# A change to a kernel

A Trainium2 kernel in raw Bass. Each change is traced through the code before it is run; then its result is given, and at the end why.

## The inputs

From the reference program:

~~~python
D_MODEL = 1024
BATCH = 1
SEQ = 256
DEPTH = 2
N_HEADS = 16
HEAD_DIM = D_MODEL // N_HEADS
ROPE_THETA = 10000.0
NORM_EPS = 1e-6
PLE_DIM = 256
N_MIXERS = 2
N_MOBA_LAYERS = (DEPTH + 1) // 2
N_NSA_LAYERS = DEPTH // 2
NEG_INF = -1e30
FORCE_SCORE = 1e30
MOBA_BLOCK = 256
MOBA_TOPK = 3
MOBA_Q_CHUNK = 16
MOBA_IN = 4 * D_MODEL
NSA_KV_GROUPS = 4
NSA_HEADS_PER_GROUP = N_HEADS // NSA_KV_GROUPS
NSA_KV_DIM = NSA_KV_GROUPS * HEAD_DIM
NSA_N_BRANCH = 3
CMP_LEN = 32
CMP_STRIDE = 16
CMP_HIDDEN = 4 * HEAD_DIM
SEL_BLOCK = 64
SEL_TOPN = 16
WINDOW = 512
NSA_Q_CHUNK = 64
NSA_IN = D_MODEL + 2 * NSA_N_BRANCH * NSA_KV_DIM + NSA_N_BRANCH * N_HEADS + D_MODEL
N_MEM = 256
RMS_EPS = 1e-6
MAX_POS_OFFSET = 1024
MASK_VALUE = -1e30
SSM_GROUPS = 32
SSM_GROUP_CH = 16
SSM_WIDTH = SSM_GROUPS * SSM_GROUP_CH
SSM_STATE = 64
MLA_HEADS = 8
MLA_Q_RANK = 512
MLA_KV_RANK = 256
MLA_NOPE = 64
MLA_ROPE = 32
MLA_V = 64
MLA_WIDTH = MLA_HEADS * MLA_V
Q_BLOCK = 128
HG_HEADS = 4
HG_DK = 128
def setup_inputs(seed=0):
    out = dict(first_inputs(seed))
    for name, value in second_inputs(seed + 1).items():
        if name != "x":
            out[name + "_2"] = value
    return out
def setup_inputs(seed=0):
    import zlib
    import numpy as np
    out = dict(_drawn_inputs(seed))
    spreads = {}
    factors = {'norm_gain': 8.0,
     'moba_q_gain': 8.0,
     'moba_k_gain': 8.0,
     'nsa_q_gain': 8.0,
     'nsa_k_gain': 8.0,
     'nsa_cmp_pe': 3.075,
     'ple_gate_gain': 64.0,
     'ssm_lam_re_2': 64.0,
     'ssm_lam_im_2': 32.344,
     'ssm_b_re_2': 44.424,
     'ssm_b_im_2': 44.496,
     'ssm_c_re_2': 45.224,
     'ssm_c_im_2': 45.072,
     'ssm_log_step_2': 33.856,
     'mla_q_norm_2': 8.0,
     'mla_kv_norm_2': 6.324,
     'hg_lb_2': 21.792,
     'hg_g_norm_2': 22.144,
     'norm_cross_2': 8.0,
     'norm_mem_2': 6.224,
     'ssm_d_2': 8.0,
     'ssm_w_glu_2': 8.0,
     'norm_ffn_2': 8.0,
     'ffn_w_gate_up_2': 3.691,
     'ffn_w_down_2': 3.707}
    for name, (base, spread) in spreads.items():
        noise = np.random.default_rng([zlib.crc32(name.encode()), seed]).standard_normal(out[name].shape)
        drawn = base * np.exp(spread * noise) if base else spread * noise
        out[name] = __import__('jax').numpy.asarray(drawn.astype(out[name].dtype))
    for name, factor in factors.items():
        out[name] = (out[name] * factor).astype(out[name].dtype)
    return out
~~~

## The kernel

This version passes the check below. Parts that the changes do not touch are left out, as marked.

~~~python
from contextlib import ExitStack
import numpy as np
import concourse.bass as bass
from concourse import mybir
from concourse.alu_op_type import AluOpType as ALU
F32 = mybir.dt.float32
F32R = mybir.dt.float32r
I32 = mybir.dt.int32
I8 = mybir.dt.int8
ACT = mybir.ActivationFunctionType
AX = mybir.AxisListType
P = 128
D = 1024
T = 256
TT = T // P
KD = D // P
# ... lines 17 to 19 left out
RING = 6
UNIT = 2048
BANKS = 8
# ... lines 23 to 25 left out
H, HD = 16, 64
KV = 4
# ... lines 28 to 38 left out
V1 = dict(norm0=0, norm1=8, ple0=16, ple1=24, pe=32)
V2 = dict(mix=0, cross=8, mem=16, ffn=24, q=32, kv=36, lb0=38, lb1=42, hgn=46, skip=47,
          lam_re=51, lam_im=67, step=96)
class Line:
    def __init__(self, known):
        self.known = known
        self.count, self.base, self.marks = 0, None, {}
        self.layer = known["layer"] if known else 0
    def mark(self, name, in_layer):
        self.marks[name] = (self.count, in_layer)
    def at(self, name, l):
        if not self.known:
            return 1
        value, in_layer = self.known["marks"][name]
        return value + l * self.layer if in_layer else value
# ... lines 54 to 59 left out
class Hand:
    def __init__(self, prog, name, bank_evac):
        self.p, self.line, self.bank_evac = prog, prog.lines[name], bank_evac
        self.l = 0
    def step(self, ins, mark=None):
        self.line.count += 1
        if mark is not None:
            self.line.mark(mark, self.p.in_layer)
    def last(self):
        return self.line.count + self.l * self.line.layer if self.p.in_layer else self.line.count
    def at(self, who, mark):
        return self.p.lines[who].at(mark, self.l)
    def bank(self, key):
        return self.p.groups[key][0]
    def evac_value(self, key):
        bank, value, in_layer = self.p.groups[key]
        return value + self.l * self.p.bank_layer[bank] if in_layer else value
    def evacuations(self, *keys):
        last = {}
        for key in keys:
            bank, value, _ = self.p.groups[key]
            if bank not in last or value > self.p.groups[last[bank]][1]:
                last[bank] = key
        return [(self.bank_evac[bank], self.evac_value(key)) for bank, key in last.items()]
    def evacuated(self, key, ins):
        self.p.evacs[key] = self.p.evacs.get(key, 0) + 1
# ... lines 86 to 113 left out
def weight_plan_layer(A, l):
# ... lines 115 to 143 left out
    for c in range(0, FF, 256):
        out.append(("fg", (8, 256), kview(A["ffn_w_gate_up_2"][l], 0, 8, c, 256)))
        out.append(("fu", (8, 256), kview(A["ffn_w_gate_up_2"][l], 0, 8, FF + c, 256)))
    for c in range(FF // P // 2):
        out.append(("fd", (2, 1024), kview(A["ffn_w_down_2"][l], 2 * c, 2, 0, 1024)))
    while len(out) % RING:
        out.append(None)
    return out
# ... lines 152 to 161 stand in the diff
        n -= RING
    return kind, first, n
def build(nc, A, out, known, looped):
    plan1 = weight_plan_first(A)
    plan2 = [weight_plan_layer(A, l) for l in range(DEPTH)]
    prog = Program(known)
    with ExitStack() as ctx:
        def sb(name, shape, dt=F32):
            return ctx.enter_context(nc.sbuf_tensor(name, shape, dt))
        def sem(name):
            return ctx.enter_context(nc.semaphore(name))
        banks = [ctx.enter_context(nc.psum_tensor(f"bank{i}", [P, 512], F32)) for i in range(BANKS)]
# ... lines 174 to 179 stand in the diff
        act_done = sem("act_done")
        dve_done = sem("dve_done")
        pool_done = sem("pool_done")
        for name in ("pe", "dve", "act", "pool", "sp"):
            prog.lines[name] = Line(known["lines"][name] if known else None)
        ring = sb("ring", [P, RING, UNIT])
        x = sb("x", [P, TT, D])
        xn = sb("xn", [P, TT, D])
        hT = sb("hT", [P, KD, T])
        ident = sb("ident", [P, P])
        causal3 = sb("causal3", [P, 3, P])
# ... lines 191 to 193 left out
        cos_t = sb("cos_t", [P, P])
# ... lines 195 to 200 left out
        rows = sb("rows", [P, P])
        vt = sb("vt", [P, P])
# ... lines 203 to 207 left out
        hs_b = sb("hs_b", [P, 64])
        hs_c = sb("hs_c", [P, 64])
# ... lines 210 to 213 left out
        memn = sb("memn", [P, KD, T])
# ... lines 215 to 237 left out
        qk = take(2, TT, H, HD)
# ... lines 239 to 243 left out
        zs = take(KD, T)
# ... lines 245 to 259 left out
        x2 = vf.rearrange("p t h d -> p (t h d)").rearrange("p (s g t) -> p s g t", s=2, g=KV)
        flat_v = [sc.rearrange("p a b -> p (a b)")[:, 960 * i:960 * (i + 1)].rearrange("p (j n) -> p j n", j=16)
                  for i in range(2)]
        mem_in = zs.rearrange("p k t -> p (k t)").rearrange("p (t d) -> p t d", t=TT)
# ... lines 264 to 336 left out
        def over_arena(name, at, shape):
            with ExitStack() as scope:
                if at:
                    scope.enter_context(nc.sbuf_tensor(f"{name}_starts", [P, at], F32))
                return scope.enter_context(nc.sbuf_tensor(name, shape, F32R))
# ... lines 342 to 367 left out
        def in_layers(e, eng, body, before=lambda: None):
# ... lines 369 to 387 left out
        def _(pe):
# ... lines 389 to 405 left out
            def closed(key, ins):
                e.step(ins.then_inc(pe_done, 1), ("group", key))
            def unit(name):
                plan, n = unit_at["plan"], unit_at["n"]
                unit_at["n"] += 1
                s = n % RING
                got, (nk, ncol), _ = plan[n]
                assert got == name, (got, name, n)
                value = 16 * (unit_at["base"][s] + slot_loads(plan, n))
                pe.wait_ge(unit_ready[s], value + e.l * 16 * unit_at["layer"][s]
                           if prog.in_layer else value)
                return ring[:, s, 0:nk * ncol].rearrange("p (k n) -> p k n", k=nk)
            def unit_used():
                e.line.mark(("unit", unit_at["plan"] is plan1, unit_at["n"] - 1), prog.in_layer)
# ... lines 420 to 423 left out
            def feature_major(key, w, src, nk, m0, nm, evacs=1):
                b = opened(key, evacs)
                for m in range(nm):
                    for k in range(nk):
                        ins = pe.matmul(b[:, m * T:(m + 1) * T], w[:, k, (m0 + m) * P:(m0 + m + 1) * P],
                                        src[:, k, :], start=(k == 0), stop=(k == nk - 1))
                closed(key, ins)
# ... lines 431 to 443 left out
            def norm_pe(n, evacs=2):
                pe.wait_ge(dve_done, e.at("dve", ("xn", n)))
                for j in range(KD // 2):
                    transposes(("nT", n, j), [(256 * i + P * tt, xn[:, tt, (2 * j + i) * P:(2 * j + i + 1) * P])
                                              for i in range(2) for tt in range(TT)], evacs=evacs)
# ... lines 449 to 451 left out
            def units_fm(name, key, src, count):
                for i in range(count):
                    w = unit(name)
                    feature_major((key, i), w, src, 8, 0, 2)
                    unit_used()
# ... lines 457 to 470 left out
            def causal_scores(key, q, k):
                b = opened(key, 1)
                pe.matmul(b[:, 0:P], q[:, 0:P], k[:, 0:P], start=True, stop=True)
                ins = pe.matmul(b[:, P:3 * P], q[:, P:T], k[:, 0:T], start=True, stop=True)
# ... lines 475 to 487 stand in the diff
            for a in range(2):
                pe.wait_ge(dve_done, e.at("dve", ("roped", "m", a)))
                src = qk[:, a, :, :, :].rearrange("p t h d -> p t (h d)")
# ... lines 491 to 524 left out
            def ple_pe(i):
# ... lines 526 to 533 left out
                unit_used()
                norm_pe(("pl", i))
                norm_ready(("pl", i))
                units_tm("gate", ("pg", i), hT, 4)
            pT_in = pT.rearrange("p a b -> p (a b)")[:, 0:2 * T].rearrange("p (k t) -> p k t", k=2)
            ple_pe(0)
            norm_pe("n1")
            norm_ready("n1")
# ... lines 542 to 553 stand in the diff
                ws = [unit("cmp"), unit("cmp")]
                for m in range(2):
                    for j in range(16):
# ... lines 557 to 577 left out
            pe.wait_ge(dve_done, e.at("dve", ("roped", "n", 0)))
# ... lines 579 to 874 left out
        def _(act):
            e = Hand(prog, "act", bank_evac)
            before = [None]
            def norm_act(n, src, ready=()):
                for s_, v_ in e.evacuations(*ready):
                    act.wait_ge(s_, v_)
                if before[0] is not None:
                    act.wait_ge(pe_done, e.at("pe", ("group", ("nT", before[0], KD // 2 - 1))))
                before[0] = n
                for tt in range(TT):
                    ins = act.activation(xn[:, tt, :], src[:, tt, :], ACT.Square, accum_out=st_a[:, 0, tt:tt + 1])
                    e.step(ins.then_inc(act_done, 1), ("sq", n))
                act.wait_ge(dve_done, e.at("dve", ("ms", n)))
                e.step(act.activation(st_c[:, :], st_b[:, :], ACT.Sqrt).then_inc(act_done, 1), ("rt", n))
            def norm_evac_act(n, gain, dst=hT):
                for j in range(0, KD // 2, 2):
                    act.wait_ge(pe_done, e.at("pe", ("group", ("nT", n, j))))
                    b = banks[e.bank(("nT", n, j))]
                    for i in range(2):
                        k, src = 2 * j + i, b[:, T * i:T * (i + 1)]
                        if gain is None:
                            ins = act.activation(dst[:, k, :], src, ACT.Copy)
                        else:
                            ins = act.activation(dst[:, k, :], src, ACT.Copy, scale=vt[:, gain + k:gain + k + 1])
                        e.evacuated(("nT", n, j), ins.then_inc(bank_evac[e.bank(("nT", n, j))], 1))
            def evac(key, dst, cols, func=ACT.Copy, p=P, src=None):
                act.wait_ge(pe_done, e.at("pe", ("group", key)))
                b = banks[e.bank(key)]
                src = b[0:p, 0:cols] if src is None else src(b)
                if len(dst.shape) == 3 and len(src.shape) == 2:
                    src = src.rearrange("p (a b) -> p a b", a=dst.shape[1])
                if len(dst.shape) == 4 and len(src.shape) == 2:
                    src = src.rearrange("p (a b c) -> p a b c", a=dst.shape[1], b=dst.shape[2])
                e.evacuated(key, act.activation(dst, src, func).then_inc(bank_evac[e.bank(key)], 1))
# ... lines 909 to 913 left out
                        copies(i - lag)
            def causal_exps(s, slot, c0):
                for tt, (a, b) in enumerate(((0, P), (P, 3 * P))):
# ... lines 917 to 935 stand in the diff
                evac(("mz", j), zs[:, 2 * j:2 * j + 2, :], 512, ACT.Silu)
            for j in range(4):
                evac(("mT", 0, j), qT[:, 2 * j:2 * j + 2, :], 512)
# ... lines 939 to 945 left out
            def ple_act(i, ready):
# ... lines 947 to 950 left out
                norm_act(("pl", i), x, ready)
                norm_evac_act(("pl", i), V1[f"ple{i}"])
# ... lines 953 to 955 left out
            act.wait_ge(dve_done, e.at("dve", ("x", 0)))
            norm_act("n1", x)
# ... lines 958 to 975 stand in the diff
            evac(("cv", 1), vcf[0:NCMP, :, :], 256, p=NCMP)
            act.wait_ge(dve_done, e.at("dve", ("hms", "kc")))
            e.step(act.activation(hs_c[0:NCMP, 0:4], hs_b[0:NCMP, 0:4], ACT.Sqrt).then_inc(act_done, 1), ("hrt", "kc"))
# ... lines 979 to 1000 left out
            def layer(l):
# ... lines 1002 to 1006 left out
                e.step(act.activation(s5v[:, 0, :], vt[:, V2["step"]:V2["step"] + SB], ACT.Exp).then_inc(act_done, 1), "s_step")
# ... lines 1008 to 1043 left out
                e.step(act.activation(mst[:, 2, :], mst[:, 1, :], ACT.Sqrt).then_inc(act_done, 1), "mla_rt")
# ... lines 1045 to 1075 left out
                def between_levels(n):
                    name, j = BETWEEN_LEVELS[n]
                    if name != "mo2":
                        dst, func = (hv, ACT.Copy) if name == "hi" else (hg, ACT.Silu)
# ... lines 1080 to 1147 left out
        def _(dve):
            e = Hand(prog, "dve", bank_evac)
            tt_, ts_, stt_ = dve.tensor_tensor, dve.tensor_scalar, dve.scalar_tensor_tensor
            def norm_dve(n, src, dst=xn):
                dve.wait_ge(act_done, e.at("act", ("sq", n)))
                e.step(ts_(st_b[:, :], st_a[:, 0, :], 1.0 / D, EPS, ALU.mult, ALU.add).then_inc(dve_done, 1), ("ms", n))
                dve.wait_ge(act_done, e.at("act", ("rt", n)))
                e.step(dve.reciprocal(st_b[:, :], st_c[:, :]).then_inc(dve_done, 1))
                dve.wait_ge(dve_done, e.last())
                for tt in range(TT):
                    e.step(ts_(dst[:, tt, :], src[:, tt, :], st_b[:, tt:tt + 1], None, ALU.mult).then_inc(dve_done, 1), ("xn", n))
            def norm_evac_dve(n, gain, dst=hT):
                for j in range(1, KD // 2, 2):
                    dve.wait_ge(pe_done, e.at("pe", ("group", ("nT", n, j))))
                    b = banks[e.bank(("nT", n, j))]
                    for i in range(2):
                        k, src = 2 * j + i, b[:, T * i:T * (i + 1)]
                        if gain is None:
                            ins = dve.tensor_copy(dst[:, k, :], src)
                        else:
                            ins = ts_(dst[:, k, :], src, vt[:, gain + k:gain + k + 1], None, ALU.mult)
                        e.evacuated(("nT", n, j), ins.then_inc(bank_evac[e.bank(("nT", n, j))], 1))
            def evac(key, dst, cols, p=P, src=None):
                dve.wait_ge(pe_done, e.at("pe", ("group", key)))
                b = banks[e.bank(key)]
                src = b[0:p, 0:cols] if src is None else src(b)
                if len(dst.shape) == 3 and len(src.shape) == 2:
                    src = src.rearrange("p (a b) -> p a b", a=dst.shape[1])
                e.evacuated(key, dve.tensor_copy(dst, src).then_inc(bank_evac[e.bank(key)], 1))
            def reduce_angle(dst, kk, ang, mark):
                e.step(ts_(kk, ang, 1.0 / (2 * np.pi), ROUND, ALU.mult, ALU.add).then_inc(dve_done, 1))
                dve.wait_ge(dve_done, e.last())
                e.step(ts_(kk, kk, -ROUND, None, ALU.add).then_inc(dve_done, 1))
                dve.wait_ge(dve_done, e.last())
                e.step(stt_(dst, kk, -TWO_PI[0], ang, ALU.mult, ALU.add).then_inc(dve_done, 1))
                dve.wait_ge(dve_done, e.last())
                for part in TWO_PI[1:]:
                    e.step(stt_(dst, kk, -part, dst, ALU.mult, ALU.add).then_inc(dve_done, 1))
                    dve.wait_ge(dve_done, e.last())
                e.step(ts_(dst, dst, PI, -PI, ALU.min, ALU.max).then_inc(dve_done, 1), mark)
                dve.wait_ge(dve_done, e.last())
            def head_norm(n, v, p, count, gain_of, tmp_v):
                e.step(tt_(tmp_v, v, v, ALU.mult).then_inc(dve_done, 1))
                dve.wait_ge(dve_done, e.last())
                e.step(dve.tensor_reduce(hs_a[0:p, 0:count], tmp_v, AX.X, ALU.add).then_inc(dve_done, 1))
                dve.wait_ge(dve_done, e.last())
                e.step(ts_(hs_b[0:p, 0:count], hs_a[0:p, 0:count], 1.0 / HD, EPS, ALU.mult, ALU.add).then_inc(dve_done, 1), ("hms", n))
                dve.wait_ge(act_done, e.at("act", ("hrt", n)))
                e.step(dve.reciprocal(hs_a[0:p, 0:count], hs_c[0:p, 0:count]).then_inc(dve_done, 1))
                dve.wait_ge(dve_done, e.last())
                e.step(tt_(v, v, bc(hs_a[0:p, 0:count], 2, [count, HD]), ALU.mult).then_inc(dve_done, 1))
                dve.wait_ge(dve_done, e.last())
                for part, gain in gain_of:
                    e.step(tt_(part, part, bc(gains[0:p, gain, :], 1, [part.shape[1], HD]), ALU.mult).then_inc(dve_done, 1))
                dve.wait_ge(dve_done, e.last())
            def rope(v, c, s, half, t, mark):
                a, b = v.shape[1], v.shape[2]
                x1, x2_ = v[:, :, :, 0:half], v[:, :, :, half:2 * half]
                c, s = bc(c, 2, [a, b, half]), bc(s, 2, [a, b, half])
                e.step(tt_(t[0], x1, c, ALU.mult).then_inc(dve_done, 1))
                e.step(tt_(t[1], x2_, s, ALU.mult).then_inc(dve_done, 1))
                e.step(tt_(t[2], x2_, c, ALU.mult).then_inc(dve_done, 1))
                e.step(tt_(t[3], x1, s, ALU.mult).then_inc(dve_done, 1))
                dve.wait_ge(dve_done, e.last())
                e.step(tt_(x1, t[0], t[1], ALU.subtract).then_inc(dve_done, 1))
                e.step(tt_(x2_, t[2], t[3], ALU.add).then_inc(dve_done, 1), mark)
                dve.wait_ge(dve_done, e.last())
            def temps(p, a, b, half):
                return [tmp[0:p, i, 0:a * b * half].rearrange("p (a b c) -> p a b c", a=a, b=b) for i in range(4)]
# ... lines 1217 to 1224 left out
            def causal_max(bank_key, s, slot, c0, scale):
                dve.wait_ge(pe_done, e.at("pe", ("group", bank_key)))
                b = banks[e.bank(bank_key)]
                e.evacuated(bank_key, stt_(s, b[:, 0:384], scale, causal3[:, :, :].rearrange("p a b -> p (a b)"),
                                      ALU.mult, ALU.add).then_inc(bank_evac[e.bank(bank_key)], 1))
                for s_, v_ in e.evacuations(bank_key):
# ... lines 1231 to 1236 stand in the diff
            dve.wait_ge(dve_done, e.last())
            for tt in range(TT):
                e.step(ts_(angles[:, 32 * tt:32 * tt + 32], freqs[:, 0:32], pos_f[:, tt:tt + 1], None, ALU.mult).then_inc(dve_done, 1))
                e.step(ts_(angles[:, 96 + 16 * tt:112 + 16 * tt], freqs[:, 32:48], pos_f[:, 3 + tt:4 + tt], None, ALU.mult).then_inc(dve_done, 1))
# ... lines 1241 to 1251 stand in the diff
            dve.wait_ge(dve_done, e.last())
            e.step(ts_(chm[:, 0, 0:1], chm[:, 0, 1:2], -1.0, 1.0, ALU.mult, ALU.add).then_inc(dve_done, 1))
# ... lines 1254 to 1268 stand in the diff
            head_norm("m", qkf, P, 64, [(qkf[:, 0:32, :], 0), (qkf[:, 32:64, :], 1)],
                      tmp.rearrange("p a b -> p (a b)").rearrange("p (n d) -> p n d", d=HD))
            for a in range(2):
                rope(qk[:, a], cos_t[:, 0:64].rearrange("p (t c) -> p t c", t=TT),
                     sin_t[:, 0:64].rearrange("p (t c) -> p t c", t=TT), 32, temps(P, TT, H, 32), ("roped", "m", a))
# ... lines 1274 to 1277 left out
            def m_scores(h):
                if h >= 3:
                    dve.wait_ge(pe_done, e.at("pe", ("group", ("mp", h - 3))))
# ... lines 1281 to 1284 left out
            def gated_out(key, h):
                if h % 2:
                    j = h // 2
                    dve.wait_ge(pe_done, e.at("pe", ("group", (key, j))))
                    b = banks[e.bank((key, j))]
                    e.evacuated((key, j), tt_(oT1[:, j, :], b[:, 0:T], zs[:, j, :], ALU.mult).then_inc(bank_evac[e.bank((key, j))], 1))
# ... lines 1291 to 1293 left out
            def add_x(key, j):
                dve.wait_ge(pe_done, e.at("pe", ("group", (key, j))))
                b = banks[e.bank((key, j))]
                xs = x[:, :, 256 * j:256 * (j + 1)]
                e.evacuated((key, j), tt_(xs, xs, b[:, :].rearrange("p (t c) -> p t c", t=TT), ALU.add).then_inc(bank_evac[e.bank((key, j))], 1))
            def ple_dve(i, key):
# ... lines 1300 to 1305 left out
                for j in range(4):
# ... lines 1307 to 1311 left out
                    e.step(tt_(xs, xs, g_tmp[:, j], ALU.add).then_inc(dve_done, 1), ("x", i))
                    dve.wait_ge(dve_done, e.last())
            ple_dve(0, "mw")
            norm_dve("n1", x)
# ... lines 1316 to 1321 stand in the diff
                v = kvr[:, kind]
                head_norm(n, v, P, 8, [(v, gain)], tmp_rows[:, 0:8, :])
                rope(v.rearrange("p (t g) d -> p t g d", t=TT), cos1, sin1, 32, temps(P, TT, KV, 32), ("roped", n))
            for s in range(2):
                for j in range(2):
                    dve.wait_ge(pe_done, e.at("pe", ("group", ("cx", s, j))))
                    b = banks[e.bank(("cx", s, j))]
                    e.evacuated(("cx", s, j), dve.tensor_copy(
                        x2[HD:P, s, 2 * j:2 * j + 2, 0:T - 1],
                        b[HD:P, :].rearrange("p (g t) -> p g t", g=2)[:, :, 1:T]).then_inc(bank_evac[e.bank(("cx", s, j))], 1))
            for s in range(2):
                for s_, v_ in e.evacuations(("cx", s, 0), ("cx", s, 1)):
                    dve.wait_ge(s_, v_)
                for g in range(KV):
                    for a in range(2):
                        src = x2[:, s, g, 16 * a:16 * a + 240].rearrange("p (n j c) -> p j n c", n=NCMP, c=2)[:, :, :, 0]
# ... lines 1338 to 1348 stand in the diff
            head_norm("kc", v, NCMP, KV, [(v, 3)], tmp_rows[0:NCMP, 0:KV, :])
            rope(v.unsqueeze(1), cos_t[0:NCMP, 64:96].unsqueeze(1), sin_t[0:NCMP, 64:96].unsqueeze(1), 32,
                 temps(NCMP, 1, KV, 32), None)
            e.step(dve.tensor_copy(kcd[0:NCMP], bc(v, 2, [KV, 2, HD])).then_inc(dve_done, 1), "ckv")
            def n_scores(h):
                k = h % 3
                if h >= 3:
                    dve.wait_ge(pe_done, e.at("pe", ("group", ("np", h - 3, 2))))
                dve.wait_ge(pe_done, e.at("pe", ("group", ("ns", h, 0))))
                b = banks[e.bank(("ns", h, 0))]
                e.evacuated(("ns", h, 0), stt_(sc[:, k, 768:800], b[:, 0:32], HD ** -0.5,
                                          cmp_neg.rearrange("p a b -> p (a b)"), ALU.mult, ALU.add).then_inc(bank_evac[e.bank(("ns", h, 0))], 1))
# ... lines 1361 to 1379 left out
            def layer(l):
# ... lines 1381 to 1385 left out
                dve.wait_ge(pe_done, e.at("pe", ("group", "vt2")))
                b = banks[e.bank("vt2")]
                e.evacuated("vt2", dve.tensor_copy(vt[:, :], b[:, 0:P]).then_inc(bank_evac[e.bank("vt2")], 1))
# ... lines 1389 to 1407 left out
                e.step(tt_(sv(11), sv(11), sv(12), ALU.add).then_inc(dve_done, 1))
# ... lines 1409 to 1412 left out
                e.step(ts_(sv(8), sv(8), -2.0, 1.0, ALU.mult, ALU.add).then_inc(dve_done, 1), "s_cos")
# ... lines 1414 to 1418 left out
                e.step(ts_(sv(9), sv(9), -1.0, None, ALU.add).then_inc(dve_done, 1))
# ... lines 1420 to 1638 left out
                for u in range(2):
                    for tt in range(TT):
                        xs = x[:, tt, 512 * u:512 * (u + 1)]
                        dve.wait_ge(pe_done, e.at("pe", ("group", ("xw", u, tt))))
                        b = banks[e.bank(("xw", u, tt))]
                        e.evacuated(("xw", u, tt), tt_(xs, xs, b[:, :], ALU.add).then_inc(bank_evac[e.bank(("xw", u, tt))], 1))
# ... lines 1645 to 1647 left out
                for j in range(KD // 2):
                    dve.wait_ge(bank_evac[e.bank(("nT", "n4", j))], e.evac_value(("nT", "n4", j)) - 2)
                    b = banks[e.bank(("nT", "n4", j))]
                    for k in range(2 * j, 2 * j + 2):
                        ins = stt_(h_low[:, k, :], b[:, T * (k % 2):T * (k % 2 + 1)], vt[:, V2["ffn"] + k:V2["ffn"] + k + 1],
                                   h_high[:, k, :].bitcast(F32), ALU.mult, ALU.subtract)
                        e.evacuated(("nT", "n4", j), ins.then_inc(bank_evac[e.bank(("nT", "n4", j))], 1))
                for i in range(n_down):
# ... lines 1656 to 1658 left out
                    dve.wait_ge(pe_done, e.at("pe", ("group", ("fu", i))))
# ... lines 1660 to 1668 left out
                for tt in range(TT):
                    for c in range(2):
                        xs = x[:, tt, 512 * c:512 * (c + 1)]
                        dve.wait_ge(pe_done, e.at("pe", ("group", ("fd", tt, c))))
                        b = banks[e.bank(("fd", tt, c))]
                        e.evacuated(("fd", tt, c), tt_(xs, xs, b[:, :], ALU.add).then_inc(bank_evac[e.bank(("fd", tt, c))], 1))
                for s_, v_ in e.evacuations(*[("fd", tt, c) for tt in range(TT) for c in range(2)]):
                    dve.wait_ge(s_, v_)
            def product(key, u, j, branch):
                m, k = 4 * u + 2 * j, j % 2
                dve.wait_ge(pe_done, e.at("pe", ("group", (key, u, j))))
# ... lines 1680 to 1694 left out
        def _(pool):
            e = Hand(prog, "pool", bank_evac)
            def select(out, pattern, base, cm, fill, op=ALU.is_ge):
                e.step(pool.affine_select(out=out, in_=out, compare_op=op, fill=fill, base=base,
# ... lines 1699 to 1705 stand in the diff
            for n, half in ((0, HD // 2), (32, ROPE // 2)):
                f = np.float32(10000.0) ** (-np.arange(half, dtype=np.float32) / np.float32(half))
                for i in range(half):
                    e.step(pool.memset(freqs[:, n + i:n + i + 1], float(f[i])).then_inc(pool_done, 1))
            e.step(pool.memset(ones[:, :], 1.0).then_inc(pool_done, 1))
            e.step(pool.memset(causal3[:, :, :], 0.0).then_inc(pool_done, 1))
            e.step(pool.memset(cmp_neg, 0.0).then_inc(pool_done, 1))
# ... lines 1713 to 1721 stand in the diff
                select(m, [[P, TT], [-CS, NCP]], -(CL - 1), 1, fill)
                e.step(pool.memset(m[:, :, NCMP:], fill).then_inc(pool_done, 1))
                pool.wait_ge(pool_done, e.last())
            e.step(pool.memset(level_mask[:, :, :], 0).then_inc(pool_done, 1))
            pool.wait_ge(pool_done, e.last())
            for n, L in enumerate([0] + LEVELS[:-1]):
# ... lines 1728 to 1739 left out
            def normalise(s, slot, c0, norm, mark):
                for tt, (a, b) in enumerate(((0, P), (P, 3 * P))):
                    e.step(scaled(s[:, a:b], s[:, a:b], norm[:, slot, c0 + tt:c0 + tt + 1]).then_inc(pool_done, 1), mark)
# ... lines 1743 to 1749 left out
            for a, n in enumerate(("ks", "kw")):
                pool.wait_ge(dve_done, e.at("dve", ("roped", n)))
                pool.wait_ge(pe_done, e.at("pe", ("group", ("cx", a, 1))))
# ... lines 1753 to 1765 left out
            def layer(l):
# ... lines 1767 to 1769 left out
                e.step(pool.tensor_tensor(e_im[:, :, 0:1], causal3[:, 1, 0:SB].unsqueeze(2),
                                         causal3[:, 1, 0:SB].unsqueeze(2), ALU.add).then_inc(pool_done, 1))
# ... lines 1772 to 1775 left out
                while n < T:
# ... lines 1777 to 1788 left out
                    e.step(pool.tensor_tensor(s2, s2, tm, ALU.add).then_inc(pool_done, 1), "tables")
                    pool.wait_ge(pool_done, e.last())
                    n *= 2
                for blk in range(SB):
# ... lines 1793 to 1803 left out
                    e.step(pool.tensor_tensor(x_st[:, k, 1, :], x_tm[:, 2, :], x_tm[:, 3, :], ALU.add).then_inc(pool_done, 1), ("state", blk))
# ... lines 1805 to 1814 left out
                pool.wait_ge(pe_done, e.at("pe", ("group", ("lo", 3))))
                for buf, n in ((hQ, 2 * HH * T), (hKp, 2 * HH * T), (hA, HH * 3 * P)):
                    flat_buf = buf.rearrange("p a b c -> p (a b c)")
                    zeros = causal3[:, 1, 0:1].to_broadcast([P, n])
                    e.step(pool.tensor_tensor(flat_buf, zeros, zeros, ALU.add).then_inc(pool_done, 1), "h_init")
                def add_merged(key):
                    for u in range(2):
                        for j in range(2):
# ... lines 1823 to 1826 left out
                            e.step(pool.tensor_tensor(mv, mv, m_tmp2[:, j % 2, :], ALU.add).then_inc(pool_done, 1), ("mg", key, 2 * u + j))
# ... lines 1828 to 1833 left out
                for k in range(KD):
                    e.step(scaled(memT[:, k, :], memn[:, k, :], vt[:, V2["mem"] + k:V2["mem"] + k + 1]).then_inc(pool_done, 1), "memT")
# ... lines 1836 to 1843 left out
        @block.sync
        def _(sp):
            e = Hand(prog, "sp", bank_evac)
# ... lines 1847 to 1852 stand in the diff
            def row_view(v):
                return v.rearrange("(r c) -> r c", c=P)
            def load_unit(plan, n, before):
                if plan[n] is None:
                    return
                if before is not None:
                    if before[0] == "unit" and not before[1] and is_split(before[2]):
                        sp.wait_ge(dve_done, e.at("dve", ("low", before[2] - ffn_first)))
                    else:
                        sp.wait_ge(pe_done, e.at("pe", before))
                _, (nk, nc_), src = plan[n]
# ... lines 1864 to 1875 stand in the diff
            start(pos_i[:, 3:5], A["positions_2"][0].rearrange("(t p) -> p t", p=P),
                  allow_slow_non_contiguous=True)
            start(w2s, A["nsa_cmp_w2"][0].rearrange("s (k p) d -> p s k d", p=P))
# ... lines 1879 to 1887 stand in the diff
                                (V2["ffn"], 8, "norm_ffn_2"), (V2["q"], 4, "mla_q_norm_2"), (V2["kv"], 2, "mla_kv_norm_2"),
                                (V2["hgn"], 1, "hg_g_norm_2")):
                    param(rows[c:c + n, :], row_view(A[v][l]))
                for i in range(DEPTH):
                    param(rows[V2["lb0"] + 4 * i:V2["lb0"] + 4 * i + 4, :], row_view(A["hg_lb_2"][i]))
                param(rows[V2["skip"]:V2["skip"] + 4, :], A["ssm_d_2"][l].rearrange("(q g) c -> q (g c)", q=4))
                for c, v in ((V2["lam_re"], "ssm_lam_re_2"), (V2["lam_im"], "ssm_lam_im_2")):
                    param(rows[c:c + SB, :], A[v][l].rearrange("(b g) n -> b (g n)", g=2))
                param(lsr[96:112, :], A["ssm_log_step_2"][l].rearrange("(b g) -> b g", g=2))
                for i, v in enumerate(("ssm_b_re_2", "ssm_b_im_2")):
                    param(b_raw[:, i], A[v][l].rearrange("(b g) n c -> (g n) b c", g=2))
# ... lines 1899 to 1906 stand in the diff
            for l in range(DEPTH):
                for n in range(n_layer):
                    if n >= RING:
                        e.l = l
                        load_unit(plan2[l], n, ("unit", False, n - RING))
                    elif l == 0:
                        load_unit(plan2[l], n, used(prev(n), plan1))
# ... lines 1914 to 1916 left out
                    if n == late and l + 1 < DEPTH:
                        e.l = l
                        for s_, v_ in e.evacuations(("fu", FF // 256 - 1)):
                            sp.wait_ge(s_, v_)
                        params(l + 1)
            e.l = DEPTH - 1
            sp.wait_ge(pe_done, e.at("pe", ("group", ("fu", FF // 256 - 1))))
            sp.dma_start(nfin, A["norm_final_2"].rearrange("(a d) -> a d", a=1).to_broadcast([P, D])).then_inc(out_stored, 16)
            sp.wait_ge(dve_done, e.at("dve", "final"))
            sp.dma_start(out.rearrange("a (t p) d -> p (a t) d", p=P), xn[:, :, :]).then_inc(out_stored, 16)
            sp.wait_ge(out_stored, 32)
# ... lines 1928 to 1941 left out
def kernel(**inputs):
# ... lines 1943 to 1946 left out
    for _ in range(2):
        nc = _bacc.Bacc("TRN2", target_bir_lowering=False, num_devices=1)
        A = {}
        for name in _INS:
            a = arrays[f"in_{name}_dram"]
            A[name] = nc.dram_tensor(f"in_{name}_dram", a.shape, mybir.dt.from_np(a.dtype), kind="ExternalInput").ap()
# ... lines 1953 to 1956 left out
~~~

## The check

Each version is built for the chip and then run in the instruction-level simulator with its race detector on. The run must end, and the outputs must be finite and agree with the reference within bounds. A version can fail by a data race, a semaphore race, a deadlock, NaN or inf, wrong values, a read of memory that it has not written, or a refusal by the build. The simulator fills memory that was never written with NaN and refuses most reads of bytes that still belong to an earlier tile.

## Change 1, to the kernel above

~~~diff
--- before.py
+++ after.py
@@ -152,10 +152,13 @@
 def slot_loads(plan, i):
     return sum(1 for j in range(i % RING, i + 1, RING) if plan[j] is not None)
 GU_LOW = 24000
-START_LOADS = 13
+FIRST_LOADS = 4
+START_LOADS = 9
 GATES_EARLY = 7
 BETWEEN_LEVELS = [("hi", 0), ("hi", 1), ("hg", 0), ("hg", 1), ("mo2", 0), ("mo2", 1), ("mo2", 2), ("mo2", 3)]
 PARAM_LOADS = 17
+def last_unit(plan):
+    return max(n for n, u in enumerate(plan) if u is not None)
 def used(mark, plan):
     kind, first, n = mark
     while plan[n] is None:
@@ -174,6 +177,7 @@
         bank_evac = [sem(f"bank_evac{i}") for i in range(BANKS)]
         unit_ready = [sem(f"unit_ready{i}") for i in range(RING)]
         params_ready = sem("params_ready")
+        first_ready = sem("first_ready")
         start_ready = sem("start_ready")
         out_stored = sem("out_stored")
         pe_done = sem("pe_done")
@@ -475,13 +479,14 @@
                 closed(key, ins)
             def causal_moved(key, s):
                 transposes(key, [(P * j, s[:, P * j:P * (j + 1)]) for j in range(3)])
-            pe.wait_ge(start_ready, 16 * START_LOADS)
-            pe.wait_ge(pool_done, e.at("pool", "constants"))
+            pe.wait_ge(first_ready, 16 * FIRST_LOADS)
+            pe.wait_ge(pool_done, e.at("pool", "ident"))
             transposes("vt1", [(0, rows[0:64, :])])
-            norm_pe("mem")
             norm_pe("n0")
             norm_ready("n0")
             units_tm("q", "mq", hT, 4)
+            pe.wait_ge(start_ready, 16 * START_LOADS)
+            norm_pe("mem")
             units_tm("k", "mk", hT, 4)
             units_tm("v", "mv", hT, 4)
             units_fm("z", "mz", hT, 4)
@@ -542,12 +547,17 @@
             units_tm("q", "nq", hT, 4)
             units_tm("kv", "nk", hT, 6)
             units_tm("gl", "ng", hT, 1)
-            units_fm("z", "nz", hT, 4)
+            for i in range(2):
+                feature_major(("nz", i), unit("z"), hT, 8, 0, 2)
+                unit_used()
             for s in range(2):
                 pe.wait_ge(pool_done, e.at("pool", ("dup", s)))
                 for j in range(2):
                     transposes(("cx", s, j), [(T * i + P * tt, dup[:, s, tt * KV + 2 * j + i, :, :].rearrange("p c d -> p (c d)"))
                                               for i in range(2) for tt in range(TT)], evacs=2)
+            for i in range(2, 4):
+                feature_major(("nz", i), unit("z"), hT, 8, 0, 2)
+                unit_used()
             for s in range(2):
                 pe.wait_ge(dve_done, e.at("dve", ("flat", s)))
                 b = opened(("ch", s), 1)
@@ -917,19 +927,22 @@
                     ins = act.activation(s[:, a:b], s[:, a:b], ACT.Exp, bias=a_max[:, slot, c0 + tt:c0 + tt + 1],
                                          accum_out=a_sum[:, slot, c0 + tt:c0 + tt + 1])
                     yield ins
+            act.wait_ge(first_ready, 16 * FIRST_LOADS)
+            norm_act("n0", x)
+            for s_, v_ in e.evacuations("vt1"):
+                act.wait_ge(s_, v_)
+            norm_evac_act("n0", V1["norm0"])
             act.wait_ge(start_ready, 16 * START_LOADS)
             act.wait_ge(dve_done, e.at("dve", "reduced"))
             e.step(act.activation(sin_t[:, :], tr_b[:, :], ACT.Sin).then_inc(act_done, 1))
             e.step(act.activation(cos_t[:, :], tr_b[:, :], ACT.Sin, scale=0.5).then_inc(act_done, 1), "sines")
-            norm_act("mem", mem_in)
-            norm_evac_act("mem", None, memn)
-            norm_act("n0", x)
-            for s_, v_ in e.evacuations("vt1"):
-                act.wait_ge(s_, v_)
-            norm_evac_act("n0", V1["norm0"])
             for a, name in ((0, "mq"), (1, "mk")):
                 for j in range(4):
                     evac((name, j), qk[:, a, :, 4 * j:4 * j + 4, :].rearrange("p t h d -> p t (h d)"), 512)
+                    if name == "mq" and j == 2:
+                        norm_act("mem", mem_in)
+                if name == "mq":
+                    norm_evac_act("mem", None, memn)
             act.wait_ge(dve_done, e.at("dve", ("hms", "m")))
             e.step(act.activation(hs_c[:, :], hs_b[:, :], ACT.Sqrt).then_inc(act_done, 1), ("hrt", "m"))
             for j in range(4):
@@ -958,18 +971,22 @@
             norm_evac_act("n1", V1["norm1"])
             for j in range(4):
                 evac(("nq", j), qk[:, 0, :, 4 * j:4 * j + 4, :].rearrange("p t h d -> p t (h d)"), 512)
+            def head_root(n, c):
+                act.wait_ge(dve_done, e.at("dve", ("hms", n)))
+                e.step(act.activation(hs_c[:, 0:c], hs_b[:, 0:c], ACT.Sqrt).then_inc(act_done, 1), ("hrt", n))
             for j in range(6):
                 evac(("nk", j), kvr[:, j, :, :], 512)
+                if j == 1:
+                    head_root("nq", 32)
             evac(("ng", 0), gl_s[:, :, :, :], 96, ACT.Sigmoid)
-            for j in range(4):
+            for j, n in enumerate(("ks", "kw")):
+                head_root(n, 8)
                 evac(("nz", j), zs[:, 2 * j:2 * j + 2, :], 512, ACT.Silu)
-            for n, c in (("ks", 8), ("kw", 8), ("nq", 32)):
-                act.wait_ge(dve_done, e.at("dve", ("hms", n)))
-                e.step(act.activation(hs_c[:, 0:c], hs_b[:, 0:c], ACT.Sqrt).then_inc(act_done, 1), ("hrt", n))
-                if n == "kw":
-                    for s in range(2):
-                        for j in range(2):
-                            evac(("cx", s, j), x2[0:HD, s, 2 * j:2 * j + 2, :], 512, p=HD)
+            for s in range(2):
+                for j in range(2):
+                    evac(("cx", s, j), x2[0:HD, s, 2 * j:2 * j + 2, :], 512, p=HD)
+            for j in range(2, 4):
+                evac(("nz", j), zs[:, 2 * j:2 * j + 2, :], 512, ACT.Silu)
             for s in range(2):
                 evac(("ch", s), hid[:, s, :, :], 120, ACT.Gelu_apprx_tanh)
             evac(("cv", 0), kcf[0:NCMP, :, :], 256, p=NCMP)
@@ -1231,6 +1248,14 @@
                     dve.wait_ge(s_, v_)
                 dve.tensor_reduce(a_max[:, slot, c0:c0 + 1], s[:, 0:P], AX.X, ALU.max, negate=True)
                 return dve.tensor_reduce(a_max[:, slot, c0 + 1:c0 + 2], s[:, P:3 * P], AX.X, ALU.max, negate=True)
+            dve.wait_ge(first_ready, 16 * FIRST_LOADS)
+            dve.wait_ge(pe_done, e.at("pe", ("group", "vt1")))
+            b = banks[e.bank("vt1")]
+            e.evacuated("vt1", dve.tensor_copy(vt[:, 0:64], b[:, 0:64]).then_inc(bank_evac[e.bank("vt1")], 1))
+            for s_, v_ in e.evacuations("vt1"):
+                dve.wait_ge(s_, v_)
+            norm_dve("n0", x)
+            norm_evac_dve("n0", V1["norm0"])
             dve.wait_ge(start_ready, 16 * START_LOADS)
             dve.wait_ge(pool_done, e.at("pool", "constants"))
             e.step(dve.tensor_copy(pos_f[:, 0:5], pos_i[:, 0:5]).then_inc(dve_done, 1))
@@ -1241,11 +1266,6 @@
             e.step(ts_(angles[:, 64:96], freqs[:, 0:32], pos_f[:, 2:3], None, ALU.mult).then_inc(dve_done, 1))
             dve.wait_ge(dve_done, e.last())
             reduce_angle(tr_b[:, :], tr_a[:, :], angles[:, :], "reduced")
-            dve.wait_ge(act_done, e.at("act", "sines"))
-            e.step(tt_(cos_t[:, :], cos_t[:, :], cos_t[:, :], ALU.mult).then_inc(dve_done, 1))
-            dve.wait_ge(dve_done, e.last())
-            e.step(ts_(cos_t[:, :], cos_t[:, :], -2.0, 1.0, ALU.mult, ALU.add).then_inc(dve_done, 1))
-            dve.wait_ge(dve_done, e.last())
             e.step(ts_(chm_i[:, 1:2], chm_i[:, 0:1], 4, 1, ALU.logical_shift_right, ALU.bitwise_and).then_inc(dve_done, 1))
             dve.wait_ge(dve_done, e.last())
             e.step(dve.tensor_copy(chm[:, 0, 1:2], chm_i[:, 1:2]).then_inc(dve_done, 1))
@@ -1254,15 +1274,13 @@
             dve.wait_ge(dve_done, e.last())
             e.step(ts_(chm[:, 1, :], chm[:, 0, :], -1.0, None, ALU.mult).then_inc(dve_done, 1))
             dve.wait_ge(dve_done, e.last())
-            dve.wait_ge(pe_done, e.at("pe", ("group", "vt1")))
-            b = banks[e.bank("vt1")]
-            e.evacuated("vt1", dve.tensor_copy(vt[:, 0:64], b[:, 0:64]).then_inc(bank_evac[e.bank("vt1")], 1))
-            for s_, v_ in e.evacuations("vt1"):
-                dve.wait_ge(s_, v_)
             norm_dve("mem", mem_in)
             norm_evac_dve("mem", None, memn)
-            norm_dve("n0", x)
-            norm_evac_dve("n0", V1["norm0"])
+            dve.wait_ge(act_done, e.at("act", "sines"))
+            e.step(tt_(cos_t[:, :], cos_t[:, :], cos_t[:, :], ALU.mult).then_inc(dve_done, 1))
+            dve.wait_ge(dve_done, e.last())
+            e.step(ts_(cos_t[:, :], cos_t[:, :], -2.0, 1.0, ALU.mult, ALU.add).then_inc(dve_done, 1))
+            dve.wait_ge(dve_done, e.last())
             for s_, v_ in e.evacuations(*[("mq", j) for j in range(4)], *[("mk", j) for j in range(4)]):
                 dve.wait_ge(s_, v_)
             qkf = qk.rearrange("p a t h d -> p (a t h d)").rearrange("p (n d) -> p n d", d=HD)
@@ -1316,6 +1334,11 @@
             norm_evac_dve("n1", V1["norm1"])
             cos1, sin1 = (t[:, 0:64].rearrange("p (t c) -> p t c", t=TT) for t in (cos_t, sin_t))
             tmp_rows = tmp.rearrange("p a b -> p (a b)").rearrange("p (n d) -> p n d", d=HD)
+            for s_, v_ in e.evacuations(*[("nq", j) for j in range(4)]):
+                dve.wait_ge(s_, v_)
+            v = qkf[:, 0:32, :]
+            head_norm("nq", v, P, 32, [(v, 2)], tmp_rows[:, 0:32, :])
+            rope(qk[:, 0], cos1, sin1, 32, temps(P, TT, H, 32), ("roped", "n", 0))
             for n, kind, gain in (("ks", 2, 4), ("kw", 4, 5)):
                 for s_, v_ in e.evacuations(("nk", kind)):
                     dve.wait_ge(s_, v_)
@@ -1338,11 +1361,6 @@
                         c0 = V1["pe"] + 16 * s + 8 * a
                         e.step(tt_(flat_v[s][:, 8 * a:8 * a + 8, NCMP * g:NCMP * (g + 1)], src,
                                   bc(vt[:, c0:c0 + 8], 2, [8, NCMP]), ALU.add).then_inc(dve_done, 1), ("flat", s))
-            for s_, v_ in e.evacuations(*[("nq", j) for j in range(4)]):
-                dve.wait_ge(s_, v_)
-            v = qkf[:, 0:32, :]
-            head_norm("nq", v, P, 32, [(v, 2)], tmp_rows[:, 0:32, :])
-            rope(qk[:, 0], cos1, sin1, 32, temps(P, TT, H, 32), ("roped", "n", 0))
             for s_, v_ in e.evacuations(("cv", 0)):
                 dve.wait_ge(s_, v_)
             v = kcf[0:NCMP, :, :]
@@ -1699,7 +1717,10 @@
                                              pattern=pattern, channel_multiplier=cm).then_inc(pool_done, 1))
                 pool.wait_ge(pool_done, e.last())
             e.step(pool.memset(rows[:, :], 0.0).then_inc(pool_done, 1), "rows_clear")
+            e.step(pool.memset(ident[:, :], 0.0).then_inc(pool_done, 1))
             pool.wait_ge(pool_done, e.last())
+            select(ident[:, :], [[-1, P]], 0, 1, 1.0, ALU.not_equal)
+            e.line.mark("ident", False)
             e.step(pool.iota(pos_i[:, 0:2], [[P, TT]], base=0, channel_multiplier=1).then_inc(pool_done, 1))
             e.step(pool.iota(pos_i[:, 2:3], [[0, 1]], base=CL - 1, channel_multiplier=CS).then_inc(pool_done, 1))
             e.step(pool.iota(chm_i[:, 0:1], [[0, 1]], base=0, channel_multiplier=1).then_inc(pool_done, 1))
@@ -1713,9 +1734,7 @@
             e.step(pool.memset(cmp_on, 1.0).then_inc(pool_done, 1))
             e.step(pool.memset(kcT, 0.0).then_inc(pool_done, 1))
             e.step(pool.memset(vcf, 0.0).then_inc(pool_done, 1))
-            e.step(pool.memset(ident[:, :], 0.0).then_inc(pool_done, 1))
             pool.wait_ge(pool_done, e.last())
-            select(ident[:, :], [[-1, P]], 0, 1, 1.0, ALU.not_equal)
             for i in (0, 2):
                 select(causal3[:, i, :], [[-1, P]], 0, 1, NEG)
             for m, fill in ((cmp_neg, NEG), (cmp_on, 0.0)):
@@ -1847,6 +1866,9 @@
             def start(dst, src, **how):
                 sp.dma_start(dst, src, **how).then_inc(start_ready, 16)
                 loads.append(1)
+            def first(dst, src):
+                sp.dma_start(dst, src).then_inc(first_ready, 16)
+                loads.append(1)
             def param(dst, src):
                 sp.dma_start(dst, src).then_inc(params_ready, 16)
                 loads.append(1)
@@ -1864,12 +1886,16 @@
                 s = n % RING
                 sp.dma_start(ring[:, s, 0:nk * nc_].rearrange("p (k n) -> p k n", k=nk), src).then_inc(unit_ready[s], 16)
             loads = []
-            start(x[:, :, :], A["x"][0].rearrange("(t p) d -> p t d", p=P))
+            first(x[:, :, :], A["x"][0].rearrange("(t p) d -> p t d", p=P))
+            sp.wait_ge(pool_done, e.at("pool", "rows_clear"))
+            first(rows[0:16, :], A["norm_gain"].rearrange("l (r c) -> (l r) c", c=P))
+            first(rows[16:32, :], A["ple_gate_gain"].rearrange("l (r c) -> (l r) c", c=P))
+            first(rows[32:64, :], A["nsa_cmp_pe"][0].rearrange("s (j i) d -> (s j) (i d)", i=2))
+            assert len(loads) == FIRST_LOADS
+            loads.clear()
+            for n in range(RING):
+                load_unit(plan1, n, None)
             start(mem_in, A["mem_2"][0].rearrange("(t p) d -> p t d", p=P))
-            sp.wait_ge(pool_done, e.at("pool", "rows_clear"))
-            start(rows[0:16, :], A["norm_gain"].rearrange("l (r c) -> (l r) c", c=P))
-            start(rows[16:32, :], A["ple_gate_gain"].rearrange("l (r c) -> (l r) c", c=P))
-            start(rows[32:64, :], A["nsa_cmp_pe"][0].rearrange("s (j i) d -> (s j) (i d)", i=2))
             for i, (name, n) in enumerate((("moba_q_gain", 1), ("moba_k_gain", 1), ("nsa_q_gain", 1), ("nsa_k_gain", 3))):
                 src = A[name].rearrange("a d -> a d") if n == 1 else A[name].rearrange("a b d -> a (b d)")
                 start(gains[:, i:i + n, :].rearrange("p a b -> p (a b)"), src.to_broadcast([P, n * HD]))
@@ -1879,9 +1905,6 @@
             for i in range(2):
                 start(p_in[:, i], A["p"][i, 0].rearrange("(t p) d -> p t d", p=P))
             assert len(loads) == START_LOADS
-            for n in range(len(plan1)):
-                load_unit(plan1, n, ("unit", True, n - RING) if n >= RING else None)
-            last1 = plan1
             def params(l):
                 loads.clear()
                 for c, n, v in ((V2["mix"], 8, "norm_mix_2"), (V2["cross"], 8, "norm_cross_2"), (V2["mem"], 8, "norm_mem_2"),
@@ -1899,8 +1922,12 @@
                 for i, v in enumerate(("ssm_c_re_2", "ssm_c_im_2")):
                     param(c_raw[:, i], A[v][l].rearrange("(q g) c n -> (g c) q n", q=4))
                 assert len(loads) == PARAM_LOADS
-            sp.wait_ge(dve_done, e.at("dve", ("x", 1)))
-            params(0)
+            early = last_unit(plan1) - 2
+            for n in range(RING, len(plan1)):
+                if n == early:
+                    sp.wait_ge(pe_done, e.at("pe", ("group", ("no", KD - 1))))
+                    params(0)
+                load_unit(plan1, n, ("unit", True, n - RING))
             n_layer = len(plan2[0])
             late = n_layer - 4
             prev = lambda n: ("unit", True, len(plan1) + n - RING)
~~~

### Trace

1. The diff, in order.
- Constants: `FIRST_LOADS = 4`, `START_LOADS` goes from 13 to 9; new `last_unit(plan)`.
- New semaphore `first_ready`.
- PE start: waits on `first_ready` and pool mark "ident"; order becomes vt1, n0, mq, then `start_ready`, mem, mk.
- PE middle: nz 0 and 1, the four cx groups, nz 2 and 3, ch.
- ACT start: n0 first, then the sines, mq 0..2, squares and root of mem, mq 3, mem evacuation into `memn`.
- ACT middle: `head_root` for nq after nk 1, ks and kw around nz 0 and 1, cx, nz 2 and 3.
- DVE: vt1 copy and n0 first; cos work after mem; nq head norm and rope before ks and kw (`hs_a/b/c`, `tmp`, `qk`).
- Pool: `ident` built first, with a mark.
- SP: `first` loads, six ring units, the other start loads, and `params(0)` inside the plan1 loop.

2. Load counts. `first` is called for `x` and three row blocks: 4, so the wait is 64. `start` is called for `mem_in` (1), gains (4), `pos_i` (1), `w2s` (1), `p_in` (2): 9, wait 144. Both asserts agree, with `loads.clear()` between. Every waiter waits for the full total of its semaphore, so partial increments from several DMAs cannot satisfy it; the Trainium skill's DMA page states that only the full count means the data landed. Closed.

3. Pool. `rows` memset is step 1, `ident` memset step 2, then a wait for 2, then `select(ident...)` is step 3 with its own wait. `e.line.mark("ident", False)` records count 3. Can "rows_clear", value 1, be met by the `ident` memset before the `rows` memset finishes? Both increments come from one queue, and the skill calls the GpSimdE queue strict FIFO but also says its cores are not barriered. Completion of an instruction is joined over all eight cores, and core *k* begins instruction N+1 only after its own share of N, so instruction 2 cannot be complete on all cores before instruction 1 is. Closed.
The iotas write `pos_i[:, 0:3]`; the DMA writes `pos_i[:, 3:5]`: disjoint.

4. PE lost its wait on "constants". What does it still read from those memsets? `rows` and `ident` are covered by 64 and 3. Anything later follows `norm_pe("mem")`, whose `pe.wait_ge(dve_done, e.at("dve", ("xn", n)))` comes after the DVE's `dve.wait_ge(pool_done, e.at("pool", "constants"))`. ACT writing `vcf` over the pool's memset follows its wait for "reduced", also after that DVE wait. Closed.

5. The first norm. ACT squares `x` into `xn` after 64; `before[0]` is None, nothing has used `xn` yet. DVE waits vt1, copies `vt[:, 0:64]`, does ms, reciprocal, two `xn` writes. PE transposes four n0 groups; ACT evacuates j = 0, 2 and DVE j = 1, 3. ACT reads `vt` gains after `e.evacuations("vt1")`. Closed.

6. The second norm, mem. `norm_act("mem")` waits for `("nT", "n0", 3)`, so `xn` is free, and that group follows the DVE's n0 `xn` writes, so `st_a`, `st_b`, `st_c` are free too. Could there be a cycle? ACT reaches it after "reduced" (DVE needs only start loads, constants and n0), sines, and mq 0..2 (PE needs hT and units). ACT then waits for `("ms", "mem")`; DVE reaches it without waiting for the sines, because the cos block moved below mem. DVE then waits for `("rt", "mem")`, which ACT supplies before mq 3. PE issues mq 3 before `norm_pe("mem")`. ACT takes mq 3, then mem 0 and 2; DVE takes mem 1 and 3. Bank choice is in the left-out `opened`; no group that PE must free here is evacuated behind a wait for a later group: n0 and mq 0..2 are already evacuated, and mq 3 follows only the root. Closed.
`mem_in` is `zs`. The mz evacuation on ACT follows the mem evacuation, hence PE's mem transposes, hence the DVE read of `mem_in`. `hT` is not overwritten, as mem goes to `memn`. The next norm waits for `("nT", "mem", 3)`.

7. cos and sin. DVE waits "sines", squares `cos_t`, scales it, waits, then ropes later. ACT's sines come before its mem work. Closed.

8. nq on the second mixer. DVE waits for nq 0..3 evacuations, writes `hs_b[:, 0:32]`, marks hms nq; ACT, after nk 0 and 1, takes the root. DVE needs no nk for this, so no cycle. Then ks: nk 2 evacuated, hms ks, and ACT answers after nk 5 and ng. kw: nk 4, hms kw, answered after nz 0. Middle trip: `head_root("kw", 8)` overwrites `hs_c` only after hms kw, which DVE issues after the ks rope, past its `hs_c` read. `hs_b` for ks is written after hrt nq, so ACT has read it. `tmp` reuse is on DVE, and each `rope` and `head_norm` ends with a wait. `tmp_rows[:, 0:32, :]` is the span used before. Closed.

9. Did PE rely on "roped n 0" being late? It was after ks, kw, cx and flat. PE now still waits for `("flat", s)` for both s before it, and flat is issued after ks, kw and cx on DVE. The earlier mark weakens nothing. Closed.

10. nz and cx. PE: nz 0, nz 1, wait dup, cx 00, 01, 10, 11, nz 2, nz 3, ch. ACT: nz 0, nz 1, cx in that order, nz 2, nz 3, ch. The orders agree. DVE's cx copies read partitions 64..127 and ACT's read 0..63; different quadrants of one bank, which the skill's PSUM page says do not collide. Unit order in the plan is still four "z" before "cmp". Closed.

11. SP order. Six units load into fresh ring slots with `None`; the loop resumes at 6 with `("unit", True, n - RING)`. At `early`, the third unit from the end, SP waits for `("no", 7)`. Can PE need that unit before "no" 7? `ple_pe` takes one unit and then four gates, so the printed tail places the last three units in the gates of the second ple, after attention. No cycle follows from that.

12. `params(0)` used to wait for `("x", 1)`; now it writes `rows`, `lsr`, `b_raw`, `c_raw` after "no" 7. `rows` is read by vt1, long finished. Do `b_raw` or `c_raw` share bytes with something used by the last gated product, the output projection or ple 1? Their allocation is left out. `params(l + 1)` is already issued during a layer's FFN, which shows they live apart from the FFN's working buffers only. `params_ready` still receives 17 loads per call. This is left open; no printed line shows an alias. `last1` is removed; the printed uses name `plan1`.

13. Weighing: nothing certain is found. The riskiest new access is the early `params(0)` write into `b_raw` and `c_raw`, guarded by the wait on `("group", ("no", KD - 1))`; a race there is possible only through an unseen alias. The reordered norms close on `("nT", before[0], KD // 2 - 1)`. The forecast is a pass.

Verdict before the run: it passes the check (chance of passing: 75 in 100).

### Result

The version passed the check.

## Why change 1 passed

A near version failed with a data race:

~~~text
RaceCondition: Single-core race (core 0)
READ(causal3) without proper synchronization with prior op WRITE(causal3) which is Pool instruction #61, but this READ is only synchronized with Pool instructions through #8.
Prior Instruction I-8994 :  PL Memset out=[dt.float32@causal3_set:[[384, 128], [1, 384]]] mode=Const constant=0  update:S[pool_done]++1
Current Instruction I-8999 :  PL TensorScalarAffineSelect out=[dt.float32@causal3_set:[[384, 128], [1, 128]]] in=[R[Pool_val_-246811958_9000], dt.float32@causal3_set:[[384, 128], [1, 128]]] base=0 pattern=[[-1, 128]] channel_multiplier=1 compare_op=AluOpType.is_ge fill_value=nan  update:S[pool_done]++1
~~~

From that version to this one:

~~~diff
--- before.py
+++ after.py
@@ -1735,4 +1735,5 @@
             e.step(pool.memset(kcT, 0.0).then_inc(pool_done, 1))
             e.step(pool.memset(vcf, 0.0).then_inc(pool_done, 1))
+            pool.wait_ge(pool_done, e.last())
             for i in (0, 2):
                 select(causal3[:, i, :], [[-1, P]], 0, 1, NEG)
~~~

One place where this change can break is in Pool's set-up code. The diff deletes `e.step(pool.memset(ident[:, :], 0.0)...)` above a `pool.wait_ge(pool_done, e.last())`, and `select(ident[:, :], ...)` below it, but keeps the wait between them. That wait stands before the first `select(causal3[:, i, :], ...)`, which reads and writes `causal3` in place after `pool.memset(causal3[:, :, :], 0.0)`.

The near version lacks exactly that line. Its message names the `causal3` memset as Pool instruction #61 and the select as synchronized only through #8. Counting steps as this diff orders them gives `ident` select 3 and `causal3` memset 56: after three iotas, 48 `freqs` memsets (32 and, as `freqs[:, 32:48]` shows, 16) and `ones`. Both message numbers are 5 higher, so #8 is the `ident` select, whose helper ends in the last wait before.

Here the kept wait asks for 60, the count after the `vcf` memset, so it covers `causal3`. The rule comes from the message: queue order on Pool does not count as synchronization between a write and a later read of the same bytes. The Trainium skill's GpSimd page also says consecutive Pool instructions are no barrier between cores. The simulator pass settles nothing about the chip.

The trace in hindsight. The forecast was right, but the trace never tested the place that the near version broke. Step 3 handled the early `ident` steps, wrote "Closed" and added a line on the iotas, without reaching the deleted `ident` lines further down or the wait left between them, before the `causal3` selects. Its counts of 4, 9 and 3 hold on recount.

Step 11 rested on an inferred plan tail, and step 12 on the left-out allocation of `b_raw` and `c_raw`. The pass shows that no race or deadlock was found there in that run; it does not show the allocation. Steps 6, 8 and 10 give sound reasons for the reordered norms and evacuations.

To carry over. When set-up instructions are moved away from around a same-engine Pool wait, check that the wait stays between the remaining memsets and the in-place select that reads them.
